# A change to a kernel

A Trainium2 kernel in raw Bass. Each change is traced through the code before it is run; then its result is given, and at the end why.

## The inputs

From the reference program:

~~~python
D_MODEL = 2048
BATCH = 1
SEQ = 256
DEPTH = 1
DEC_BATCH = 8
DEC_SEQ = 4
PAST_LEN = 256
PAGE_SIZE = 128
GDN_HEADS = 8
GDN_DK = 128
GDN_DV = 128
GDN_CONV = 4
GDN_CHUNK = 64
GDN_QK_W = GDN_HEADS * GDN_DK
GDN_V_W = GDN_HEADS * GDN_DV
DSA_HEADS = 8
DSA_KV_HEADS = 2
DSA_HEAD_DIM = 128
IDX_HEADS = 8
IDX_DIM = 64
IDX_SCALE = IDX_HEADS ** -0.5 * IDX_DIM ** -0.5
DSA_TOPK = 256
Q_BLOCK = 128
ROPE_THETA = 500000.0
ROPE_FRACTION = 4
D_FF = 5632
FFN_CONV = 3
NORM_EPS = 1e-6
kernel_name = "hybrid_gdn_dsa_convffn_decode_step"
~~~

The reference program's inputs, by name, type and shape:

~~~text
x_prompt: float32 [1, 256, 2048]
x_sample: float32 [8, 4, 2048]
c_prompt: float32 [1, 2048]
c_sample: float32 [8, 2048]
cache_k: float32 [1, 20, 128, 2, 128]
cache_v: float32 [1, 20, 128, 2, 128]
cache_idx_k: float32 [1, 20, 128, 64]
page_table: int32 [8, 2]
state_gdn: float32 [1, 8, 8, 128, 128]
state_gdn_conv: float32 [1, 8, 3, 3072]
state_ffn_conv: float32 [1, 8, 2, 11264]
w_ada: float32 [1, 2048, 12288]
b_ada: float32 [1, 12288]
g_norm1: float32 [1, 2048]
w_in: float32 [1, 2048, 10328]
w_gdn_conv: float32 [1, 4, 3072]
a_log: float32 [1, 8]
dt_bias: float32 [1, 8]
g_gdn_norm: float32 [1, 128]
w_gdn_out: float32 [1, 1024, 2048]
w_dsa_out: float32 [1, 1024, 2048]
w_o: float32 [1, 2048, 2048]
g_norm2: float32 [1, 2048]
w_up: float32 [1, 2048, 11264]
w_ffn_conv: float32 [1, 3, 11264]
b_ffn_conv: float32 [1, 11264]
w_down: float32 [1, 5632, 2048]
g_final: float32 [2048]
~~~

## The kernel

This version passes the check below. Parts that the changes do not touch are left out, as marked.

~~~python
from contextlib import ExitStack
import numpy as np
import concourse.bass as bass
from concourse import mybir
P = 128
D_MODEL, SEQ, DB, TS = 2048, 256, 8, 4
PAGE, PAST, NPOOL = 128, 256, 20
H, DK, CONV = 8, 128, 4
QH, KV, HD = 8, 2, 128
IH, ID = 8, 64
D_FF, FCONV = 5632, 3
ROPE_THETA, EPS = 500000.0, 1e-6
NS = DB * TS
N = SEQ + NS
NC = 1 + DB
NCP = NC + NC % 2
KT = D_MODEL // P
KS, CT = 4, 2
SLOT = KS * CT * P
RAW, RAW_A = 8, 4
RING, RING_A = 4, 2
QKV_T, Z_T, DSA_T = 3 * H, H, 16
FT = D_FF // P
FC = 4
NCH = FT // FC
HB = 4
LV = 7
# ... lines 28 to 32 left out
HI_F = (FCONV - 1) * DB
# ... lines 34 to 36 left out
V_GF = V_G2 + KT
V_WC = V_GF + KT
V_WF = V_WC + CONV * QKV_T
V_BF = V_WF + FCONV * 2 * FT
V_GN = V_BF + 2 * FT
V_ALL = V_GN + 1
PHASES = [("ada1", 2 * KT // CT * (KT // KS)), ("small", KT // KS), ("qkv", QKV_T // CT * (KT // KS)), ("z", Z_T // CT * (KT // KS)),
          ("dsa", DSA_T // CT * (KT // KS)), ("ada2", 4 * KT // CT * (KT // KS)),
          ("out", (KT // CT) * (2 * (KT // KS) + 2 * (H // KS))), ("wo", KT // CT * (KT // KS)),
          ("ffn", NCH * 2 * FC // CT * (KT // KS) + (NCH - 1) * KT // CT), ("last", KT // CT)]
BASE = {}
_b = 0
for _n, _c in PHASES:
# ... lines 50 to 55 stand in the diff
    c["ident"] = np.eye(P, dtype=f)
    c["ones"] = np.ones((P, P), f)
    j, i = np.meshgrid(np.arange(P), np.arange(P), indexing="ij")
    c["incl"] = (i >= j).astype(f)
    c["lev"] = np.stack([((i >> (l + 1)) == (j >> (l + 1))) & (((i >> l) & 1) == 1) & (((j >> l) & 1) == 0)
                         for l in range(LV)], 1).astype(f)
    js, is_ = np.meshgrid(np.arange(NS), np.arange(NS), indexing="ij")
    same = (js % DB) == (is_ % DB)
    tj, ti = js // DB, is_ // DB
    s = np.zeros((P, 4, NS), f)
# ... lines 66 to 77 left out
    for n, d in enumerate((HD, ID)):
        rot = d // 4
        half = rot // 2
# ... lines 81 to 108 left out
def decoder_step(nc, A, O):
    f32, f32r, i32 = mybir.dt.float32, mybir.dt.float32r, mybir.dt.int32
    ALU, ACT, AX = mybir.AluOpType, mybir.ActivationFunctionType, mybir.AxisListType
    ds = bass.ds
    ctx = ExitStack()
    with ctx:
        base0 = ((nc.sbuf_base + 31) // 32) * 32
        class Place:
            def __init__(self, at):
                self.at = at
            def take(self, name, shape, dt=f32):
                size = 4 * int(np.prod(shape[1:]))
                t = nc.alloc_sbuf_tensor_at(name, shape, dt, offset=self.at)
                self.at += (size + 31) // 32 * 32
                return t
# ... lines 124 to 137 left out
        vec = fixed.take("vec", [P, V_ALL])
        ada = fixed.take("ada", [P, 6 * KT, NC])
# ... lines 140 to 153 left out
        raw = [raw_a[:, r, :, :] for r in range(RAW_A)] + [raw_b[:, r, :, :] for r in range(RAW - RAW_A)]
# ... lines 155 to 157 left out
        pl = Place(rest_at)
# ... lines 159 to 202 left out
        gq = Place(tail_at)
# ... lines 204 to 241 left out
        dt_ = Place(tail_at)
# ... lines 243 to 261 left out
        assert du.at <= dsa_at + DSA_T * N * 4
        p_t = dt_.take("p_t", [P, 3, P])
        pn = dt_.take("pn", [NS, NS])
        pn_t = dt_.take("pn_t", [P, NS])
        o_n = dt_.take("o_n", [P, 2, P])
        o_ns = dt_.take("o_ns", [NS, P])
        rot_t = dt_.take("rot_t", [P, N])
        mp = Place(qkv_at + 2 * 4 * QH * N)
        mix = mp.take("mix_hi", [P, KT, N], f32r)
        mix_lo = mp.take("mix_lo", [P, KT, N], f32r)
# ... lines 272 to 287 stand in the diff
            return ctx.enter_context(nc.semaphore(name))
        raw_in = [sem(f"raw_in{i}") for i in range(RAW)]
        raw_free = [sem(f"raw_free{i}") for i in range(RAW)]
        hi_ready = sem("hi_ready")
        lo_ready, lo_dve = sem("lo_ready"), sem("lo_dve")
        ring_free = sem("ring_free")
        cond_cp = sem("cond_cp")
        cond_done = sem("cond_done")
        grp_free = [sem(f"grp_free{i}") for i in range(4)]
        c_in = sem("c_in")
        const_in, x_in, x_back, out_done = sem("const_in"), sem("x_in"), sem("x_back"), sem("out_done")
        c_ready = sem("c_ready")
        sq_ready, sq_used, ssq_ready, rs_ready = sem("sq_ready"), sem("sq_used"), sem("ssq_ready"), sem("rs_ready")
        h_t, h_hi_ready, h_lo_ready = sem("h_t"), sem("h_hi_ready"), sem("h_lo_ready")
        conv_y, conv_used = sem("conv_y"), sem("conv_used")
        small_done = sem("small_done")
        row_dve, row_act, row_tr = sem("row_dve"), sem("row_act"), sem("row_tr")
        G = {n: sem("gdn_" + n) for n in (
            "sq ssq rowm bc nrm br qk gram kt e d t1 t1t x xs dt t kss ra rt rs u us kend qkd sa S1 ks ssm rb sb o "
            "sin spout ssout dve").split()}
        X = {n: sem("dsa_" + n) for n in (
# ... lines 309 to 322 stand in the diff
        def grp(name, sets, g, i=0, per=0):
            return g % sets, gbase[name][g % sets] + g // sets + i * (per // sets)
        stretches, uses = [], [0] * RAW
        for first, end, size in ((0, BASE["ada2"], RAW), (BASE["ada2"], BASE["out"], RAW_A), (BASE["out"], NSLOTS, RAW)):
            stretches.append((first, end, size, list(uses)))
            for s_ in range(end - first):
                uses[s_ % size] += 1
        def raw_at(name, j, i=0, per=0):
            s_ = BASE[name] + j
            first, _, size, before = next(t for t in stretches if t[0] <= s_ < t[1])
            return (s_ - first) % size, before[(s_ - first) % size] + (s_ - first) // size + i * (per // size)
# ... lines 334 to 345 stand in the diff
            eng.wait_ge(raw_free[r], use + 2)
        GA, XA = 3, 1
        assert (GA * H + XA * QH) * CT == 4 * KT
        def split_at(name, j, i=0, per=0):
            s_ = BASE[name] + j
            return s_ % (RING_A if BASE["ada2"] <= s_ < BASE["out"] else RING), s_ + i * per
        LO_DVE = BASE["small"] // 2
        block = ctx.enter_context(nc.Block())
        @block.sync
        def _(sp):
            def load(r, use, slot):
# ... lines 357 to 362 stand in the diff
                    for r in range(size):
                        if r == RAW_A:
# ... lines 365 to 376 stand in the diff
                sp.dma_start(O["y"][:, k0 * N:k1 * N], x[:, k0:k1, :].rearrange("p k n -> p (k n)")).then_inc(out_done, 16)
            sp.wait_ge(out_done, 16 * (7 + 4))
            sp.wait_ge(G["spout"], 16 * (H + 1))
            sp.wait_ge(G["ssout"], 16 * (H + 1))
        @block.gpsimd
        def _(pool):
            for r in range(RAW):
                pool.sem_inc(raw_free[r], 1)
            pool.sem_inc(ring_free, RING)
            pool.sem_inc(sq_used, 2)
            pool.sem_inc(h_lo_ready, HB)
            def lo(name, j, i=0, per=0):
                r, _ = raw_at(name, j, i, per)
                q, cnt = split_at(name, j, i, per)
                pool.wait_ge(hi_ready, cnt + 1)
                nc.gpsimd.tensor_tensor(rest[r], raw[r], w_hi[q].bitcast(f32), ALU.subtract).then_inc(lo_ready, 1)
            def h_rest(base):
                with pool.Fori(0, KT // HB) as i:
                    for s_ in range(HB):
                        pool.wait_ge(h_hi_ready, i * HB + base + s_ + 1)
                        k = i * HB + s_
                        nc.gpsimd.tensor_tensor(h_lo[:, ds(k, 1), :].rearrange("p k n -> p (k n)"), hf[:, s_, :],
                                                h_hi[:, ds(k, 1), :].rearrange("p k n -> p (k n)").bitcast(f32),
                                                ALU.subtract).then_inc(h_lo_ready, 1)
# ... lines 401 to 405 left out
            nc.gpsimd.tensor_tensor(cact[:, :, 1, :], c_f[:, :, :], cact[:, :, 0, :].bitcast(f32), ALU.subtract).then_inc(c_ready, 1)
# ... lines 407 to 422 left out
        def _(act):
            A_ = nc.scalar.activation
            act.sem_inc(conv_used, 2)
            for g_ in range(4):
                act.sem_inc(grp_free[g_], 1)
            act.dma_start(c_f[:, :, :].rearrange("p k n -> p (k n)"), A["c"]).then_inc(c_in, 16)
            act.dma_start(consts[:, :], A["consts"]).then_inc(const_in, 16)
            act.dma_start(vec[:, :], A["vec"]).then_inc(const_in, 16)
            act.dma_start(heads_v[:, :], A["heads_v"]).then_inc(const_in, 16)
            act.dma_start(x[:, :, :].rearrange("p k n -> p (k n)"), A["x"]).then_inc(x_in, 16)
            act.dma_start(ptab[:, :], A["ptab"]).then_inc(X["load"], 16)
            def hi(name, j, i=0, per=0):
                r, use = raw_at(name, j, i, per)
                q, cnt = split_at(name, j, i, per)
                act.wait_ge(raw_in[r], use * 16 + 16)
                act.wait_ge(ring_free, cnt + 1 + (RING - RING_A if name == "ada2" else 0))
                A_(w_hi[q], raw[r], ACT.Copy).then_inc(hi_ready, 1)
# ... lines 440 to 442 left out
            A_(cact[:, :, 0, :], c_f[:, :, :], ACT.Copy).then_inc(c_ready, 1)
            def squares_of(n, i, s_, tile_done=None, before=0):
                if tile_done is not None:
                    act.wait_ge(tile_done, i * 2 + (before + s_ + 1))
                act.wait_ge(sq_used, i * 2 + n * KT + s_ + 1)
                A_(sq[:, s_, :], x[:, ds(i * 2 + s_, 1), :].rearrange("p k n -> p (k n)"),
                   ACT.Square).then_inc(sq_ready, 1)
            def rms(n):
# ... lines 451 to 455 left out
                A_(rsb[:, :], rsb[:, :], ACT.Exp, scale=-0.5).then_inc(rs_ready, 1)
            def h_round(base):
                with act.Fori(0, KT // HB) as i:
                    for s_ in range(HB):
                        act.wait_ge(h_t, i * HB + base + s_ + 1)
                        A_(h_hi[:, ds(i * HB + s_, 1), :].rearrange("p k n -> p (k n)"), hf[:, s_, :],
                           ACT.Copy).then_inc(h_hi_ready, 1)
# ... lines 463 to 468 left out
            act.wait_ge(const_in, 48)
# ... lines 470 to 474 left out
            act.dma_start(cst[:, :, 0:HI_S], A["gdn_hist"].rearrange("p (t n) -> p t n", t=QKV_T)).then_inc(const_in, 16)
            LA = 4
            def silu_tiles(g, i=0, per=0):
                for c in range(CT):
                    n = g * CT + c
                    t = i * (per * CT) + n
                    act.wait_ge(conv_y, t + 1)
# ... lines 482 to 508 left out
            def z_tiles(g, i=0, per=0):
                bs, _ = grp("z", 2, g)
# ... lines 511 to 540 left out
            def norms(n, m):
# ... lines 542 to 549 left out
                for c in range(3):
                    last = A_(br[:, c, :], bank[4 + c][:, 0:N], ACT.Copy)
# ... lines 552 to 555 left out
            with act.Fori(0, H) as h:
# ... lines 557 to 561 left out
                for l in range(1, LV):
# ... lines 563 to 565 left out
                    A_(x_p[:, :, :].rearrange("p c n -> p (c n)"), bank[4][:, 0:2 * P], ACT.Copy).then_inc(G["xs"], 1)
                    hi("ada2", l + 2, h, 4 * GA)
                for c in range(2):
# ... lines 569 to 571 left out
                    A_(r_p[:, :], bank[6][:, 0:P], ACT.Copy).then_inc(G["rs"], 1)
# ... lines 573 to 575 left out
                    A_(u_p[:, :], bank[6][:, 0:P], ACT.Copy).then_inc(G["us"], 1)
                    hi("ada2", LV + 2 + c, h, 4 * GA)
                act.wait_ge(G["o"], h + 1)
                act.dma_start(O["state_p"][ds(h, 1), :, :].rearrange("h p n -> (h p) n"), st_p[:, :]).then_inc(G["spout"], 16)
# ... lines 580 to 592 left out
            def gather(b, g):
                pid = act.value_load(ptab[0:1, 2 * b + g:2 * b + g + 1], min_val=0, max_val=NPOOL - 1)
                u = ID * (b % 2)
                act.dma_start(ik_c[u:u + ID, b // 2, PAGE * g:PAGE * (g + 1)],
                              A["cik"][ds(pid, 1), :, :].rearrange("s p n -> (s p) n")).then_inc(X["load"], 16)
                act.dma_start(kt_c[:, b, :, PAGE * g:PAGE * (g + 1)],
                              A["ck"][ds(pid, 1), :, :].rearrange("s p (k n) -> (s p) k n", k=KV)).then_inc(X["load"], 16)
                act.dma_start(v_c[:, b, g, :],
                              A["cv"][ds(pid, 1), :, :].rearrange("s p n -> (s p) n")).then_inc(X["load"], 16)
# ... lines 602 to 604 left out
            act.dma_start(O["k"], dsa[:, QH:QH + KV, :].rearrange("p k n -> p (k n)")).then_inc(out_done, 16)
            act.dma_start(O["v"], dsa[:, QH + KV:QH + 2 * KV, :].rearrange("p k n -> p (k n)")).then_inc(out_done, 16)
            act.dma_start(O["ik"], ikk[0:ID, :]).then_inc(out_done, 16)
# ... lines 608 to 612 left out
            A_(vtok_s[0:NS, :], bank[5][0:NS, 0:KV * HD], ACT.Copy).then_inc(X["vtd"], 1)
            for n in range(3 * IH):
                act.wait_ge(X["idx"], n + 1)
# ... lines 616 to 624 left out
            def sparse_head(h, last):
                j0 = 4 * GA * H
# ... lines 627 to 634 left out
                A_(p_t[:, :, :].rearrange("p c n -> p (c n)"), bank[5][:, 0:3 * P], ACT.Copy).then_inc(X["pts"], 1)
# ... lines 636 to 641 left out
            def gate_tiles(which, i, g0):
                bs, _ = grp("out", 4, 4 * g0 + which)
                wait_group(act, "out", 4 * g0 + which, i, 8)
                act.wait_ge(mix_done, i * 2 + g0 + 1)
                for c in range(CT):
                    last = A_(sg[:, which, c, :], bank[2 * bs + c][:, 0:N], ACT.Sigmoid)
                last.then_inc(g_sig, 1)
                act.wait_ge(g_sig, (i * 2 + g0) * 2 + which + 1)
                act.sem_inc(grp_free[bs], 1)
            act.wait_ge(out_done, 16 * 5)
            act.wait_ge(X["end"], QH)
            for j in range(LA):
                hi("out", j)
            def out_body(i, hold=0):
                for g0 in range(2):
                    for j in range(4):
                        hi("out", LA + 12 * g0 + j, i, 24)
                    gate_tiles(0, i, g0)
                    for j in range(4, 8):
                        hi("out", LA + 12 * g0 + j, i, 24)
                    gate_tiles(1, i, g0)
                    for j in range(8, 12):
                        hi("out", LA + 12 * g0 + j, i, 24)
            with act.Fori(0, 4) as i:
                out_body(i)
# ... lines 667 to 672 stand in the diff
                    for s_ in range(2):
                        squares_of(1, (j - 11) // 4, s_, x_done)
            for g in range(6, KT // 2):
                for s_ in range(2):
                    squares_of(1, g, s_, x_done)
# ... lines 678 to 718 stand in the diff
            V = nc.vector
            T_, S_, STT, CP = V.tensor_tensor, V.tensor_scalar, V.scalar_tensor_tensor, V.tensor_copy
            row = lambda a: a.rearrange("p k n -> p (k n)")
            def cond_copy(name, g, sets, i=0, per=0):
                wait_group(dve, name, g, i, per)
                CP(cond_t[:, :], bank[2 * (g % sets)][0:2 * NCP, 0:CT * P]).then_inc(cond_cp, 1)
            def cond_bias(name, g, sets, i=0, per=0):
                n0 = g + (2 * KT // CT if name == "ada2" else 0)
                dve.wait_ge(cond_done, i * per + (n0 + 1))
                t = i * (per * CT) + n0 * CT
                T_(ada[:, ds(t, CT), :], bank[2 * (g % sets) + 1][:, 0:CT * NCP].rearrange("p (c n) -> p c n", c=CT)[:, :, 0:NC],
                   vec[:, ds(t + V_BADA, CT)].unsqueeze(2).to_broadcast([P, CT, NC]), ALU.add).then_inc(grp_free[g % sets], 1)
            dve.sem_inc(mix_done, 1)
            def ada1_pair(first, i=0):
                for g in (first, first + 1):
                    for j in (4 * g + 1, 4 * g + 3):
                        r, _ = raw_at("ada1", j, i, 8)
                        q, n = split_at("ada1", j, i, 8)
                        dve.wait_ge(hi_ready, n + 1)
                        T_(rest[r], raw[r], w_hi[q].bitcast(f32), ALU.subtract).then_inc(lo_dve, 1)
# ... lines 739 to 741 left out
                    if g == 0:
                        dve.wait_ge(const_in, 48)
# ... lines 744 to 751 left out
            def scale_shift(n, sub):
# ... lines 753 to 757 left out
                with dve.Fori(0, KT // HB) as i:
# ... lines 759 to 770 left out
                    for s_ in range(HB):
                        k = i * HB + s_
                        sh = row(ada[:, ds(k + 3 * sub * KT, 1), :])
                        T_(hf[:, s_, SEQ:].rearrange("p (t b) -> p t b", b=DB), ht[:, s_, SEQ:].rearrange("p (t b) -> p t b", b=DB),
                           sh[:, 1:NC].unsqueeze(1).to_broadcast([P, TS, DB]), ALU.add).then_inc(h_t, 1)
# ... lines 776 to 779 left out
            dve.wait_ge(const_in, 64)
            def conv(psum, c, src, y, st, tile, tap0, taps, hist, ntile, keep):
                CP(src[:, c, taps - 1:taps - 1 + SEQ], psum[:, 0:SEQ])
                CP(row(st[:, ds(tile, 1), hist:hist + NS]), psum[:, SEQ:N])
                dve.drain()
                for w_ in range(taps):
                    wc = vec[:, ds(tile + (tap0 + w_ * ntile), 1)]
                    sp_ = src[:, c, w_:w_ + SEQ]
                    ss_ = row(st[:, ds(tile, 1), DB * w_:DB * w_ + NS])
                    if w_ == 0:
                        S_(y[:, c, 0:SEQ], sp_, wc, None, ALU.mult)
                        S_(y[:, c, SEQ:], ss_, wc, None, ALU.mult)
                        CP(row(keep[:, ds(tile, 1), :]), src[:, c, SEQ:SEQ + taps - 1])
                    else:
                        STT(y[:, c, 0:SEQ], sp_, wc, y[:, c, 0:SEQ], ALU.mult, ALU.add)
                        last = STT(y[:, c, SEQ:], ss_, wc, y[:, c, SEQ:], ALU.mult, ALU.add)
                    if w_ < taps - 1:
                        dve.drain()
                return last
            bs, _ = grp("small", 1, 0)
# ... lines 800 to 805 left out
            dve.sem_inc(grp_free[bs], 1)
            dve.sem_inc(small_done, 1)
            with dve.Fori(0, 6) as i:
                for g in range(2):
                    bs, _ = grp("qkv", 2, g)
                    wait_group(dve, "qkv", g, i, 2)
                    for c in range(CT):
                        t = i * 4 + 2 * g + c
                        dve.wait_ge(conv_used, t + 1)
                        conv(bank[2 * bs + c], c, cin, cy, cst, t, V_WC, CONV, HI_S, QKV_T, cpt).then_inc(conv_y, 1)
                    dve.drain()
                    dve.sem_inc(grp_free[bs], 1)
# ... lines 818 to 838 left out
            with dve.Fori(0, 4) as i:
                for g in range(2):
                    bs, _ = grp("dsa", 2, g)
                    wait_group(dve, "dsa", g, i, 2)
                    for c in range(CT):
                        last = CP(row(dsa[:, ds(i * 4 + 2 * g + c, 1), :]), bank[2 * bs + c][:, 0:N])
# ... lines 845 to 861 left out
            with dve.Fori(0, H) as h:
# ... lines 863 to 899 left out
                for l in range(1, LV):
# ... lines 901 to 928 left out
                    w_ = 4 if l < LV - 1 else 2
# ... lines 930 to 998 left out
            def accumulate(n):
                dve.wait_ge(X["rel"], n + 1)
                h_ = n % IH
                if n < 2 * IH:
                    out_, in_, w_ = sc_p[:, n // IH, :], rel[:, n % 2, 0:SEQ], iw_t[:, n // IH, h_:h_ + 1]
                else:
                    out_, in_, w_ = sc_s[:, :], rel[0:NS, n % 2, :], iw_s[:, h_:h_ + 1]
# ... lines 1006 to 1011 left out
            sets = [(sc_p[:, 0, :], wk_p[:, 0, :], top8[:, 0, :]), (sc_p[:, 1, :], wk_p[:, 1, :], top8[:, 1, :]),
# ... lines 1013 to 1041 left out
            s_, w_, t8 = sets[2]
# ... lines 1043 to 1072 left out
            with dve.Fori(0, QH) as h:
# ... lines 1074 to 1112 left out
                dve.sem_inc(X["end"], 1)
            dve.wait_ge(out_done, 16 * 5)
            with dve.Fori(0, 4) as i:
                for g0 in range(2):
                    for which in range(2):
                        bs, _ = grp("out", 4, 4 * g0 + 2 + which)
# ... lines 1119 to 1122 left out
                        dve.drain()
                        dve.sem_inc(grp_free[bs], 1)
                    for c in range(CT):
                        T_(mt[:, c, :], mt[:, c, :], sg[:, 1, c, :], ALU.add)
                    dve.drain()
                    for c in range(CT):
                        CP(row(mix[:, ds(i * 4 + 2 * g0 + c, 1), :]), mt[:, c, :])
                    dve.drain()
                    for c in range(CT):
                        k = i * 4 + 2 * g0 + c
# ... lines 1133 to 1206 stand in the diff
                    k = i * 2 + s_
                    xt = row(x[:, ds(k, 1), :])
                    last = STT(xt, xt, vec[:, ds(k + V_GF, 1)], rsb[:, :], ALU.mult, ALU.mult)
                dve.drain()
                dve.sem_inc(y_ready, 1)
        @block.tensor
        def _(pe):
            MM = nc.tensor.matmul
            row = lambda a: a.rearrange("p k n -> p (k n)")
            def tr(out, in_, n):
                return nc.tensor.transpose(out, in_, ident[0:n, 0:n])
            def wait_rest(name, j, i, per):
                _, cnt = split_at(name, j, i, per)
# ... lines 1220 to 1225 left out
            def cond(name, g, sets, s_, i=0, per=0):
                j = 4 * g + s_
                if s_ == 0:
                    n0 = g + (2 * KT // CT if name == "ada2" else 0)
                    pe.wait_ge(cond_cp, i * per + (n0 + 3 - sets))
                r, _ = raw_at(name, j, i, 4 * per)
# ... lines 1232 to 1238 left out
                for k in range(KS):
                    last = MM(out[0:NCP, 0:CT * P], cact[:, s_ * KS + k, 0, :], rest[r][:, k, :],
                              start=False, stop=(s_ * KS + k == KT - 1))
                    if k == 0:
                        last.then_inc(ring_free, 1)
                last.then_inc(raw_free[r], 1)
            def turn(name, g, sets, i=0, per=0):
                n0 = g + (2 * KT // CT if name == "ada2" else 0)
                bs, cnt = grp(name, sets, g, i, per)
                pe.wait_ge(cond_cp, i * per + (n0 + 3))
                pe.wait_ge(grp_free[bs], cnt + 1)
                for c in range(CT):
                    last = MM(bank[2 * bs + 1][:, c * NCP:(c + 1) * NCP], cond_t[:, c * P:(c + 1) * P],
                              cv["fold"][0:2 * NCP, :], start=True, stop=True)
                last.then_inc(cond_done, 1)
            def slot(name, j, hi_of, lo_of, banks, first, last_, i=0, per=0):
                r, _ = raw_at(name, j, i, per)
                q, cnt = split_at(name, j, i, per)
                pe.wait_ge(hi_ready, cnt + 1)
                for k in range(KS):
                    for c in range(CT):
                        w_ = w_hi[q][:, k, c * P:(c + 1) * P]
                        MM(banks[c][:, 0:N], w_, hi_of(k), start=(first and k == 0), stop=False)
                        ins = MM(banks[c][:, 0:N], w_, lo_of(k), start=False, stop=False)
                wait_rest(name, j, i, per)
                for k in range(KS):
                    for c in range(CT):
                        ins = MM(banks[c][:, 0:N], rest[r][:, k, c * P:(c + 1) * P], hi_of(k),
                                 start=False, stop=(last_ and k == KS - 1))
# ... lines 1268 to 1274 stand in the diff
                for s_ in range(nslots):
# ... lines 1276 to 1281 stand in the diff
            def norm_part(n, s_, i=0):
                pe.wait_ge(sq_ready, 2 * i + (n * KT + s_ + 1))
                MM(bank[7][:, 0:N], ones, sq[:, s_ % 2, :], start=(s_ == 0), stop=(s_ == KT - 1)).then_inc(sq_used, 1)
            def norm_end(n):
                pe.wait_ge(sq_used, (n + 1) * KT + 2)
                pe.sem_inc(ssq_ready, 1)
            pe.wait_ge(c_ready, 2)
            def ada1_pair(first, i=0):
                for g in (first, first + 1):
                    for s_ in range(KT // KS):
# ... lines 1292 to 1294 left out
                    if g == 0:
                        pe.wait_ge(const_in, 48)
# ... lines 1297 to 1314 left out
            for g in (DSA_T // CT - 2, DSA_T // CT - 1):
                bs, cnt = grp("dsa", 2, g)
                pe.wait_ge(grp_free[bs], cnt + 2)
            for m, bk in ((0, 2), (3, 3)):
                for c in range(3):
                    w_ = P if c < 2 else NS
# ... lines 1321 to 1423 left out
            for c in range(3):
                w_ = P if c < 2 else NS
# ... lines 1426 to 1428 left out
            for n in range(3 * IH):
# ... lines 1430 to 1441 left out
                ins.then_inc(X["idx"], 1)
            pe.wait_ge(X["rel"], 3 * IH)
            MM(bank[2][:, 0:N], rotm[:, 0, :], dsa[:, 0, :], start=True, stop=True).then_inc(X["rotq"], 1)
            with pe.Fori(0, QH) as h:
# ... lines 1446 to 1455 left out
                MM(bank[2][:, 0:N], rotm[:, 0, :], row(dsa[:, ds((h + 1) & (QH - 1), 1), :]), start=True, stop=True).then_inc(X["rotq"], 1)
# ... lines 1457 to 1484 left out
            pe.wait_ge(X["end"], QH)
            oh, ol = (lambda k: og_hi[:, k, :]), (lambda k: og_lo[:, k, :])
            dh, dl = (lambda k: do_hi[:, k, :]), (lambda k: do_lo[:, k, :])
            with pe.Fori(0, 4) as i:
                for g0 in range(2):
                    j = 12 * g0
                    group("out", 4, 4 * g0, j, 4, hh, hl, i, 8, 24)
                    group("out", 4, 4 * g0 + 1, j + 4, 4, hh, hl, i, 8, 24)
                    group("out", 4, 4 * g0 + 2, j + 8, 2, oh, ol, i, 8, 24)
                    group("out", 4, 4 * g0 + 3, j + 10, 2, dh, dl, i, 8, 24)
            pe.wait_ge(mix_done, KT // CT + 1)
            mh, ml = (lambda k: mix[:, k, :]), (lambda k: mix_lo[:, k, :])
            for g in range(KT // CT):
                group("wo", 3, g, 4 * g, 4, mh, ml)
                for s_ in range(CT * g - CT, CT * g):
                    if s_ >= 0:
                        norm_part(1, s_)
# ... lines 1502 to 1528 stand in the diff
    k, c = w.shape
    a = w.reshape(k // (KS * P), KS, P, c // (CT * P), CT * P)
    return a.transpose(3, 0, 2, 1, 4).reshape(c // (CT * P), k // (KS * P), P, SLOT)
def feature_major(a):
    t, f = a.shape
    return np.ascontiguousarray(a.reshape(t, f // P, P).transpose(2, 1, 0))
def columns(v):
    return v.reshape(-1, P).T
def kernel(**inputs):
    import concourse.bacc as bacc
    from concourse.bass_utils import run_bass_kernel_spmd
    I = {k: np.asarray(v) for k, v in inputs.items()}
# ... lines 1541 to 1548 left out
    half = 2 * KT // CT
# ... lines 1550 to 1556 left out
    up, dn = slots_of(I["w_up"][0], None), slots_of(I["w_down"][0], None)
# ... lines 1558 to 1563 left out
    stream = np.concatenate([parts[n] for n, _ in PHASES])
# ... lines 1565 to 1567 left out
    A = {
# ... lines 1569 to 1619 left out
~~~

## The check

Each version is built for the chip and then run in the instruction-level simulator with its race detector on. The run must end, and the outputs must be finite and agree with the reference within bounds. A version can fail by a data race, a semaphore race, a deadlock, NaN or inf, wrong values, a read of memory that it has not written, or a refusal by the build. The simulator fills memory that was never written with NaN and refuses most reads of bytes that still belong to an earlier tile.

## Change 1, to the kernel above

~~~diff
--- before.py
+++ after.py
@@ -50,6 +50,26 @@
     BASE[_n] = _b
     _b += _c
 NSLOTS = _b
+SUPERS = ((0, 4), (4, 4), (8, 3))
+_b = BASE["ffn"]
+for _n, (_c, _k) in enumerate(SUPERS):
+    BASE[f"up{_n}"] = _b
+    _b += _k * 2 * FC // CT * (KT // KS)
+    BASE[f"dn{_n}"] = _b
+    _b += _k * (KT // CT)
+assert _b == NSLOTS
+def ffn_slots():
+    per, up_of = 4 * (KT // KS) + KT // CT, (0, KT // KS, 2 * (KT // KS) + KT // CT, 3 * (KT // KS) + KT // CT)
+    out = []
+    for first, count in SUPERS:
+        for c in range(first, first + count):
+            for q in range(4):
+                at = BASE["ffn"] + (q * (KT // KS) if c == 0 else per * c - KT // CT + up_of[q])
+                out += [at + k for k in range(KT // KS)]
+        for m in range(KT // CT):
+            for c in range(first, first + count):
+                out.append(BASE["last"] + m if c == NCH - 1 else BASE["ffn"] + per * c + 3 * KT // CT + m)
+    return out
 def constants():
     f = np.float32
     c = {}
@@ -272,16 +292,16 @@
         sg = mp.take("sg", [P, 2, CT, N])
         mt = mp.take("mt", [P, CT, N])
         fp = Place(np_.at)
-        act_f = fp.take("act_f", [P, CT, N])
-        act_hi = fp.take("act_hi", [P, 2, FC, N], f32r)
-        act_lo = fp.take("act_lo", [P, 2, FC, N], f32r)
-        fst = fp.take("fst", [P, 2 * FT, HI_F + NS])
+        act_hi = fp.take("act_hi", [P, 4 * FC, N], f32r)
+        act_lo = fp.take("act_lo", [P, 4 * FC, N], f32r)
+        y_g = fp.take("y_g", [P, CT, N])
+        y_v = fp.take("y_v", [P, CT, N])
+        ftl = fp.take("ftl", [P, 2 * FT, HI_F])
         fpt = fp.take("fpt", [P, 2 * FT, FCONV - 1])
-        fin = fp.take("fin", [P, CT, FCONV - 1 + SEQ])
-        fy = fp.take("fy", [P, CT, N])
-        fsil = fp.take("fsil", [P, CT, N])
-        dtmp = fp.take("dtmp", [P, NS])
-        for q_ in (pl, gq, dt_, mp, fp):
+        fh = Place(max(fp.at, mp.at))
+        hcx = fh.take("hcx", [P, 2 * FT, NS])
+        htmp = fh.take("htmp", [P, 2 * FT, DB])
+        for q_ in (pl, gq, dt_, mp, fp, fh):
             assert q_.at <= nc.sbuf_usable_end, (q_.at, nc.sbuf_usable_end)
         bank = [ctx.enter_context(nc.psum_tensor(f"bank{i}", [P, 512], f32)) for i in range(8)]
         def sem(name):
@@ -309,14 +329,16 @@
             "load rot rotd clr sw vt vtd idx rel acc newk topk q rotq s m p pn pt ptm pts o on ot end outd ikn").split()}
         g_sig, mix_done = sem("g_sig"), sem("mix_done")
         x_done = sem("x_done")
-        sil_done, act_ready, down_done = sem("sil_done"), sem("act_ready"), sem("down_done")
+        tap_done, tap_used, y_done, sil_done = sem("tap_done"), sem("tap_used"), sem("y_done"), sem("sil_done")
+        act_done, act_hi_done, act_ready, down_done = sem("act_done"), sem("act_hi_done"), sem("act_ready"), sem("down_done")
+        hist_in, hist_z = sem("hist_in"), sem("hist_z")
         y_ready = sem("y_ready")
         used = [0] * 4
         gbase = {}
         for name, groups, sets in (("ada1", 2 * KT // CT, 2), ("small", 1, 1), ("qkv", QKV_T // CT, 2), ("z", Z_T // CT, 2),
                                    ("dsa", DSA_T // CT, 2), ("ada2", 4 * KT // CT, 1),
                                    ("out", 4 * (KT // CT), 4), ("wo", KT // CT, 3),
-                                   ("ffn", NCH * 2 * FC // CT + (NCH - 1) * KT // CT, 4), ("last", KT // CT, 3)):
+                                   ("up0", 16, 2), ("dn0", 8, 2), ("up1", 16, 2), ("dn1", 8, 2), ("up2", 12, 2), ("dn2", 8, 2)):
             gbase[name] = list(used)
             for s_ in range(sets):
                 used[s_] += (groups - s_ + sets - 1) // sets
@@ -334,12 +356,9 @@
         def wait_group(eng, name, g, i=0, per=0):
             if name == "out":
                 j, per_j = 12 * (g // 4) + (3, 7, 9, 11)[g % 4], 3 * per
-            elif name == "ffn":
-                n, m = divmod(g - 4, 12)
-                j = 4 * g + 3 if g < 4 else 16 + 24 * n + (3, 7, 8, 9, 10, 11, 12, 13, 14, 15, 19, 23)[m]
-                per_j = 2 * per
-            elif name == "last":
-                j, per_j = g, per
+            elif name[:2] == "dn":
+                k = SUPERS[int(name[2])][1]
+                j, per_j = k * g + k - 1, k * per
             else:
                 j, per_j = 4 * g + 3, 4 * per
             r, use = raw_at(name, j, i, per_j)
@@ -357,6 +376,9 @@
                 sp.wait_ge(raw_free[r], use + 1)
                 sp.dma_start(raw[r].rearrange("p k c -> p (k c)"),
                              A["stream"][ds(slot, 1), :, :].rearrange("s p n -> (s p) n")).then_inc(raw_in[r], 16)
+            def load_one(r, use, at):
+                sp.wait_ge(raw_free[r], use + 1)
+                sp.dma_start(raw[r].rearrange("p k c -> p (k c)"), A["stream"][at, :, :]).then_inc(raw_in[r], 16)
             for n, (first, end, size, before) in enumerate(stretches):
                 peel = 0
                 if n == 2:
@@ -365,12 +387,16 @@
                             sp.wait_ge(X["end"], QH)
                         load(r, before[r], first + r)
                     peel = 1
+                    end = BASE["ffn"]
                 loops = (end - first) // size
                 with sp.Fori(peel, loops) as i:
                     for r in range(size):
                         load(r, i + before[r], i * size + (first + r))
                 for r in range(end - first - loops * size):
                     load(r, before[r] + loops, first + loops * size + r)
+            for j, at in enumerate(ffn_slots()):
+                r, use = raw_at("ffn", j)
+                load_one(r, use, at)
             for part in range(4):
                 k0, k1 = part * KT // 4, (part + 1) * KT // 4
                 sp.wait_ge(y_ready, k1 // 2)
@@ -667,6 +693,8 @@
             bs, _ = grp("out", 4, 4 * (KT // CT) - 1)
             wait_group(act, "out", 4 * (KT // CT) - 1)
             act.dma_start(x[:, :, :].rearrange("p k n -> p (k n)"), A["x"]).then_inc(x_back, 16)
+            act.wait_ge(hist_z, 1)
+            act.dma_start(hcx[:, :, 0:HI_F], A["ffn_hist"].rearrange("p (t n) -> p t n", t=2 * FT)).then_inc(hist_in, 16)
             for j in range(LA, 32):
                 hi("wo", j)
                 if j >= 11 and j % 4 == 3:
@@ -678,41 +706,62 @@
             rms(1)
             for j in range(LA):
                 hi("ffn", j)
-            act.dma_start(fst[:, :, 0:HI_F], A["ffn_hist"].rearrange("p (t n) -> p t n", t=2 * FT)).then_inc(const_in, 16)
             h_round(KT)
-            def ffn_silu(c0, i):
-                for c in range(CT):
-                    t = i * FC + c0 + c
-                    act.wait_ge(conv_y, QKV_T + i * FC + c0 + c + 1)
-                    A_(fsil[:, c, :], fy[:, c, :], ACT.Silu,
-                       bias=vec[:, ds(t + V_BF, 1)]).then_inc(sil_done, 1)
-            for j in range(4):
-                hi("ffn", LA + j)
-            ffn_silu(0, 0)
-            for j in range(4, 12):
-                hi("ffn", LA + j)
-            ffn_silu(2, 0)
-            for j in range(12, 16):
-                hi("ffn", LA + j)
-            with act.Fori(0, NCH - 1) as i:
-                for j in range(4):
-                    hi("ffn", 16 + LA + j, i, 24)
-                ffn_silu(0, i + 1)
-                for j in range(4, 20):
-                    hi("ffn", 16 + LA + j, i, 24)
-                ffn_silu(2, i + 1)
-                for j in range(20, 24):
-                    hi("ffn", 16 + LA + j, i, 24)
-            for j in range(LA, KT // CT):
-                hi("last", j)
-                if j >= 5:
-                    for s_ in range(2):
-                        squares_of(2, j - 5, s_, down_done, (NCH - 1) * KT)
-            for g in range(3, KT // 2):
-                for s_ in range(2):
-                    squares_of(2, g, s_, down_done, (NCH - 1) * KT)
-            act.dma_start(O["ffn_tail_s"].rearrange("p (t n) -> p t n", t=2 * FT), fst[:, :, NS:]).then_inc(out_done, 16)
+            AC = ACT.Copy
+            def taps(name, g, y, t, i=0, per=0):
+                bs, _ = grp(name, 2, g)
+                wait_group(act, name, g, i, per)
+                for c in range(CT):
+                    A_(y[:, c, 0:SEQ], bank[2 * bs + c][:, 0:SEQ], AC, scale=vec[:, ds(t + (c + V_WF + (FCONV - 1) * 2 * FT), 1)])
+                for c in range(CT):
+                    A_(fpt[:, ds(t + c, 1), :].rearrange("p k n -> p (k n)"), bank[2 * bs + c][:, SEQ - FCONV + 1:SEQ], AC)
+                    last = A_(ftl[:, ds(t + c, 1), :].rearrange("p k n -> p (k n)"), bank[2 * bs + c][:, N - HI_F:N], AC)
+                last.then_inc(tap_done, 1)
+            def silu_pair(p, t):
+                act.wait_ge(y_done, p + 1)
+                act.wait_ge(act_done, p + 1)
+                for c in range(CT):
+                    last = A_(bank[4 + c][:, 0:N], y_g[:, c, :], ACT.Silu, bias=vec[:, ds(t + (c + V_BF), 1)])
+                last.then_inc(sil_done, 1)
+            def act_round(p, at):
+                act.wait_ge(act_done, p + 2)
+                for c in range(CT):
+                    last = A_(act_hi[:, ds(at + c, 1), :].rearrange("p k n -> p (k n)"), bank[6 + c][:, 0:N], AC)
+                last.then_inc(act_hi_done, 1)
+            for j in range(LA, 8):
+                hi("ffn", j)
+            for n, (first, count) in enumerate(SUPERS):
+                up = f"up{n}"
+                with act.Fori(0, count) as i:
+                    for half in range(2):
+                        g, j = 2 * half, 8 + 8 * half
+                        p, t = i * 2 + (2 * first + half), i * FC + (FC * first + CT * half)
+                        taps(up, g, y_g, t, i, 4)
+                        hi(up, j, i, 16)
+                        hi(up, j + 1, i, 16)
+                        silu_pair(p, t)
+                        hi(up, j + 2, i, 16)
+                        hi(up, j + 3, i, 16)
+                        taps(up, g + 1, y_v, t + FT, i, 4)
+                        hi(up, j + 4, i, 16)
+                        hi(up, j + 5, i, 16)
+                        act_round(p, i * FC + CT * half)
+                        hi(up, j + 6, i, 16)
+                        hi(up, j + 7, i, 16)
+                if n < len(SUPERS) - 1:
+                    with act.Fori(0, count) as i:
+                        for j in range(8, 16):
+                            hi(f"dn{n}", j, i, 8)
+            act.wait_ge(tap_done, 4 * NCH)
+            act.dma_start(O["ffn_tail_s"], ftl[:, :, :].rearrange("p t n -> p (t n)")).then_inc(out_done, 16)
             act.dma_start(O["ffn_tail_p"], fpt[:, :, :].rearrange("p t n -> p (t n)")).then_inc(out_done, 16)
+            k = SUPERS[-1][1]
+            for m in range(KT // CT):
+                for j in range(8 + k * m, min(8 + k * m + k, k * KT // CT)):
+                    hi("dn2", j)
+                act.wait_ge(down_done, (len(SUPERS) - 1) * (KT // CT) + m + 1)
+                for s_ in range(CT):
+                    squares_of(2, m, s_)
             rms(2)
         @block.vector
         def _(dve):
@@ -1133,74 +1182,90 @@
                         T_(row(mix_lo[:, ds(k, 1), :]), mt[:, c, :], row(mix[:, ds(k, 1), :]).bitcast(f32), ALU.subtract)
                     dve.drain()
                     dve.sem_inc(mix_done, 1)
-            def residual(psum, t, gate_tile, tmp):
-                xt, gt = row(x[:, ds(t, 1), :]), row(ada[:, ds(gate_tile, 1), :])
-                STT(xt[:, 0:SEQ], psum[:, 0:SEQ], gt[:, 0:1], xt[:, 0:SEQ], ALU.mult, ALU.add)
-                T_(tmp.rearrange("p (t b) -> p t b", b=DB), psum[:, SEQ:N].rearrange("p (t b) -> p t b", b=DB),
-                   gt[:, 1:NC].unsqueeze(1).to_broadcast([P, TS, DB]), ALU.mult)
-                dve.drain()
-                return T_(xt[:, SEQ:], xt[:, SEQ:], tmp, ALU.add)
+            V.memset(hcx[:, :, HI_F:], 0.0)
+            dve.drain()
+            dve.sem_inc(hist_z, 1)
+            def residual(bs, t, gate_tile):
+                tb = lambda a: a.rearrange("p (t b) -> p t b", b=DB)
+                for c in range(CT):
+                    xt, gt = row(x[:, ds(t + c, 1), :]), row(ada[:, ds(gate_tile + (t + c), 1), :])
+                    STT(xt[:, 0:SEQ], bank[2 * bs + c][:, 0:SEQ], gt[:, 0:1], xt[:, 0:SEQ], ALU.mult, ALU.add)
+                for c in range(CT):
+                    gt, ps = row(ada[:, ds(gate_tile + (t + c), 1), :]), bank[2 * bs + c][:, SEQ:N]
+                    T_(tb(ps), tb(ps), gt[:, 1:NC].unsqueeze(1).to_broadcast([P, TS, DB]), ALU.mult)
+                dve.drain()
+                for c in range(CT):
+                    xt = row(x[:, ds(t + c, 1), :])
+                    T_(xt[:, SEQ:], xt[:, SEQ:], bank[2 * bs + c][:, SEQ:N], ALU.add)
+                dve.drain()
             dve.wait_ge(x_back, 16)
+            dve.wait_ge(hist_in, 16)
+            h_old, h_new = hcx[:, :, 0:DB], hcx[:, :, DB:HI_F]
+            wf = lambda w_: vec[:, V_WF + w_ * 2 * FT:V_WF + (w_ + 1) * 2 * FT].unsqueeze(2).to_broadcast([P, 2 * FT, DB])
+            T_(htmp[:, :, :], h_new, wf(1), ALU.mult)
+            T_(h_old, h_old, wf(0), ALU.mult)
+            dve.drain()
+            T_(h_new, h_new, wf(0), ALU.mult)
+            T_(h_old, h_old, htmp[:, :, :], ALU.add)
             for g in range(KT // CT):
                 bs, _ = grp("wo", 3, g)
                 wait_group(dve, "wo", g)
-                for c in range(CT):
-                    t = 2 * g + c
-                    residual(bank[2 * bs + c], t, t + 2 * KT, mt[:, c, 0:NS]).then_inc(x_done, 1)
-                dve.drain()
+                residual(bs, 2 * g, 2 * KT)
                 dve.sem_inc(grp_free[bs], 1)
+                dve.sem_inc(x_done, 2)
+            dve.sem_inc(act_done, 1)
+            dve.sem_inc(sil_done, 1)
+            dve.sem_inc(act_hi_done, 1)
             scale_shift(1, 1)
             dve.drain()
-            V.memset(fin[:, :, 0:FCONV - 1], 0.0)
-            dve.wait_ge(const_in, 80)
-            def ffn_gate(g, idx, half, i, per):
-                bs, _ = grp("ffn", 4, g)
-                wait_group(dve, "ffn", g, idx, per)
-                for c in range(CT):
-                    t = i * FC + 2 * half + c
-                    conv(bank[2 * bs + c], c, fin, fy, fst, t, V_WF, FCONV, HI_F, 2 * FT, fpt)
-                    dve.drain()
-                    dve.sem_inc(conv_y, 1)
+            def taps(name, g, y, t, n_tap, i, per):
+                bs, _ = grp(name, 2, g)
+                ps = lambda c: bank[2 * bs + c]
+                w_of = lambda c, w_: vec[:, ds(t + (c + V_WF + w_ * 2 * FT), 1)]
+                wait_group(dve, name, g, i, per)
+                for c in range(CT):
+                    STT(y[:, c, SEQ:], ps(c)[:, SEQ:N], w_of(c, 2), row(hcx[:, ds(t + c, 1), :]), ALU.mult, ALU.add)
+                dve.wait_ge(tap_done, n_tap)
+                for c in range(CT):
+                    STT(y[:, c, 1:SEQ], ps(c)[:, 0:SEQ - 1], w_of(c, 1), y[:, c, 1:SEQ], ALU.mult, ALU.add)
+                dve.drain()
+                for c in range(CT):
+                    STT(y[:, c, SEQ + DB:], ps(c)[:, SEQ:N - DB], w_of(c, 1), y[:, c, SEQ + DB:], ALU.mult, ALU.add)
+                for c in range(CT):
+                    STT(y[:, c, 2:SEQ], ps(c)[:, 0:SEQ - 2], w_of(c, 0), y[:, c, 2:SEQ], ALU.mult, ALU.add)
+                dve.drain()
+                for c in range(CT):
+                    STT(y[:, c, SEQ + 2 * DB:], ps(c)[:, SEQ:N - 2 * DB], w_of(c, 0), y[:, c, SEQ + 2 * DB:], ALU.mult, ALU.add)
+                dve.drain()
                 dve.sem_inc(grp_free[bs], 1)
-            def ffn_val(g, idx, half, i, per):
-                bs, _ = grp("ffn", 4, g)
-                wait_group(dve, "ffn", g, idx, per)
-                for c in range(CT):
-                    t = i * FC + 2 * half + c
-                    dve.wait_ge(sil_done, t + 1)
-                    conv(bank[2 * bs + c], c, fin, fy, fst, t + FT, V_WF, FCONV, HI_F, 2 * FT, fpt)
-                    dve.drain()
-                    STT(act_f[:, c, :], fy[:, c, :], vec[:, ds(t + FT + V_BF, 1)], fsil[:, c, :], ALU.add, ALU.mult)
-                dve.drain()
-                dve.sem_inc(grp_free[bs], 1)
-                dst = (i & 1) * FC + 2 * half
-                ah = act_hi[:, :, :, :].rearrange("p a c n -> p (a c) n")[:, ds(dst, CT), :]
-                al = act_lo[:, :, :, :].rearrange("p a c n -> p (a c) n")[:, ds(dst, CT), :]
-                CP(ah, act_f[:, :, :])
-                dve.drain()
-                T_(al, act_f[:, :, :], ah.bitcast(f32), ALU.subtract)
+            def up_pair(name, half, first, i):
+                p, t = i * 2 + (2 * first + half), i * FC + (FC * first + CT * half)
+                at = i * FC + CT * half
+                dve.wait_ge(sil_done, p + 1)
+                taps(name, 2 * half, y_g, t, p * 2 + 1, i, 4)
+                dve.sem_inc(y_done, 1)
+                taps(name, 2 * half + 1, y_v, t + FT, p * 2 + 2, i, 4)
+                dve.wait_ge(sil_done, p + 2)
+                dve.wait_ge(act_hi_done, p + 1)
+                for c in range(CT):
+                    last = STT(bank[6 + c][:, 0:N], y_v[:, c, :], vec[:, ds(t + (c + FT + V_BF), 1)], bank[4 + c][:, 0:N], ALU.add, ALU.mult)
+                dve.drain()
+                dve.sem_inc(act_done, 1)
+                dve.wait_ge(act_hi_done, p + 2)
+                for c in range(CT):
+                    T_(row(act_lo[:, ds(at + c, 1), :]), bank[6 + c][:, 0:N], row(act_hi[:, ds(at + c, 1), :]).bitcast(f32), ALU.subtract)
                 dve.drain()
                 dve.sem_inc(act_ready, 1)
-            def ffn_down(name, sets, g, idx, per):
+            for n, (first, count) in enumerate(SUPERS):
+                with dve.Fori(0, count) as i:
+                    for half in range(2):
+                        up_pair(f"up{n}", half, first, i)
                 for m in range(KT // CT):
-                    bs, _ = grp(name, sets, g + m)
-                    wait_group(dve, name, g + m, idx, per)
-                    for c in range(CT):
-                        residual(bank[2 * bs + c], 2 * m + c, 2 * m + c + 5 * KT, dtmp[:, :])
-                        dve.drain()
-                        dve.sem_inc(down_done, 1)
+                    bs, _ = grp(f"dn{n}", 2, m)
+                    wait_group(dve, f"dn{n}", m)
+                    residual(bs, 2 * m, 5 * KT)
                     dve.sem_inc(grp_free[bs], 1)
-            ffn_gate(0, 0, 0, 0, 0)
-            ffn_val(1, 0, 0, 0, 0)
-            ffn_gate(2, 0, 1, 0, 0)
-            ffn_val(3, 0, 1, 0, 0)
-            with dve.Fori(0, NCH - 1) as i:
-                ffn_gate(4, i, 0, i + 1, 12)
-                ffn_val(5, i, 0, i + 1, 12)
-                ffn_down("ffn", 4, 6, i, 12)
-                ffn_gate(14, i, 1, i + 1, 12)
-                ffn_val(15, i, 1, i + 1, 12)
-            ffn_down("last", 3, 0, 0, 0)
+                    dve.sem_inc(down_done, 1)
             dve.wait_ge(rs_ready, 3)
             with dve.Fori(0, KT // 2) as i:
                 for s_ in range(2):
@@ -1268,7 +1333,7 @@
                         if k == 0 and c == 0:
                             ins.then_inc(ring_free, 1)
                 ins.then_inc(raw_free[r], 1)
-            def group(name, sets, g, j0, nslots, hi_t, lo_t, i=0, per_g=0, per_j=0, norm=None):
+            def group(name, sets, g, j0, nslots, hi_t, lo_t, i=0, per_g=0, per_j=0, norm=None, chunk=None):
                 bs, cnt = grp(name, sets, g, i, per_g)
                 banks = (bank[2 * bs], bank[2 * bs + 1])
                 pe.wait_ge(grp_free[bs], cnt + 1)
@@ -1276,6 +1341,8 @@
                     if norm is not None:
                         pe.wait_ge(h_lo_ready, norm * KT + HB + (s_ + 1) * KS)
                         pe.wait_ge(h_hi_ready, norm * KT + (s_ + 1) * KS)
+                    if chunk is not None:
+                        pe.wait_ge(act_ready, 2 * (chunk + s_) + 2)
                     slot(name, j0 + s_, lambda k: hi_t(s_ * KS + k), lambda k: lo_t(s_ * KS + k), banks,
                          s_ == 0, s_ == nslots - 1, i, per_j)
             hh, hl = (lambda k: h_hi[:, k, :]), (lambda k: h_lo[:, k, :])
@@ -1502,27 +1569,27 @@
             for s_ in range(KT - CT, KT):
                 norm_part(1, s_)
             norm_end(1)
-            def down(name, sets, g, j, chunk, i, per_g, per_j):
-                pe.wait_ge(act_ready, chunk * 2 + 2)
-                par = (chunk & 1) * FC
-                ah = act_hi[:, :, :, :].rearrange("p a c n -> p (a c) n")
-                al = act_lo[:, :, :, :].rearrange("p a c n -> p (a c) n")
-                for m in range(KT // CT):
-                    group(name, sets, g + m, j + m, 1, lambda k: row(ah[:, ds(par + k, 1), :]), lambda k: row(al[:, ds(par + k, 1), :]),
-                          i, per_g, per_j)
-                    for s_ in range(CT * m - 2 * CT, CT * m - CT):
-                        if name == "last" and s_ >= 0:
-                            norm_part(2, s_)
-            for g in range(4):
-                group("ffn", 4, g, 4 * g, 4, hh, hl, norm=None if g else 1)
-            with pe.Fori(0, NCH - 1) as i:
-                group("ffn", 4, 4, 16, 4, hh, hl, i, 12, 24)
-                group("ffn", 4, 5, 20, 4, hh, hl, i, 12, 24)
-                down("ffn", 4, 6, 24, i, i, 12, 24)
-                group("ffn", 4, 14, 32, 4, hh, hl, i, 12, 24)
-                group("ffn", 4, 15, 36, 4, hh, hl, i, 12, 24)
-            down("last", 3, 0, 0, NCH - 1, 0, 0, 0)
-            for s_ in range(KT - 2 * CT, KT):
+            ah, al = (lambda k: act_hi[:, k, :]), (lambda k: act_lo[:, k, :])
+            for n, (first, count) in enumerate(SUPERS):
+                up, dn = f"up{n}", f"dn{n}"
+                if n == 0:
+                    for g in range(4):
+                        group(up, 2, g, 4 * g, 4, hh, hl, norm=None if g else 1)
+                peel = 1 if n == 0 else 0
+                with pe.Fori(0, count - peel) as i:
+                    for g in range(4):
+                        group(up, 2, g + 4 * peel, 4 * g + 16 * peel, 4, hh, hl, i, 4, 16)
+                if n < len(SUPERS) - 1:
+                    with pe.Fori(0, KT // CT // 2) as i:
+                        for m in range(2):
+                            group(dn, 2, m, count * m, count, ah, al, i, 2, 2 * count, chunk=first)
+                else:
+                    for m in range(KT // CT):
+                        group(dn, 2, m, count * m, count, ah, al, chunk=first)
+                        for s_ in range(CT * m - CT, CT * m):
+                            if s_ >= 0:
+                                norm_part(2, s_)
+            for s_ in range(KT - CT, KT):
                 norm_part(2, s_)
             norm_end(2)
 def slots_of(w, tiles):
~~~

### Trace

1. Hunks in order.
- `SUPERS`, `up0..dn2` bases, `ffn_slots()`: a new order over the same ffn stream slots.
- Buffers: `act_hi/act_lo` become [P,16,N]; `y_g`, `y_v`, `ftl`, `hcx`, `htmp` are new; `fst`, `fin`, `fy`, `fsil`, `dtmp`, `act_f` go.
- Semaphores `tap_done`, `tap_used`, `y_done`, `act_done`, `act_hi_done`, `hist_in`, `hist_z` are added; `gbase` gains six names with 2 sets each.
- `wait_group`: a `dn` branch.
- sync: the looped stretch stops at `BASE["ffn"]`, then `load_one` per slot.
- scalar: history DMA, `taps`, `silu_pair`, `act_round`, and new `hi` schedules for up and dn.
- vector: `hcx` setup, new `residual`, `taps`, `up_pair`.
- tensor: `chunk` wait in `group`, super loops, `norm_part(2, ..)` inside dn2.

2. Slot counts. up0 has 4·4·4=64 slots and dn0 4·8=32; up1 and dn1 the same; up2 has 48 and dn2 24. The sum is 264. The old count is ffn 11·2·4/2·4+10·8=256, plus last 8, which is 264. The assert holds, and `ffn_slots()` emits 44·4+88=264 entries.

3. Is the history carry right? `hcx[:, :, 0:8]` becomes h0·w0+h1·w1 and `8:16` becomes h1·w0, while 16:32 are zeroed by the memset. Token 0 needs w0·h0+w1·h1+w2·x0 and token 1 needs w0·h1+w1·x0+w2·x1. `taps` adds w1 from offset DB and w0 from 2·DB, so the sums match. The drain before `T_(h_new, h_new, wf(0), ..)` separates it from the `htmp` read. The DMA is held by `hist_z` and its reader by `hist_in`. This closes.

4. Are operands legal? `T_(tb(ps), tb(ps), gt..)` writes fp32 PSUM with one PSUM input. The product STT takes `y_v` from SBUF and `bank[4 + c]` from PSUM, and `act_lo` takes bank 6 plus SBUF. The Trainium skill's PSUM page allows one PSUM tensor input per VectorE instruction, so each fits.

5. Are banks 4 to 7 ordered? `silu_pair(p)` waits `act_done >= p+1`, the product of p-1 (one seed increment). DVE waits `sil_done >= p+2` before reading bank 4 and `act_hi_done >= p+1` before rewriting bank 6. ACT waits `act_done >= p+2` before reading it, and DVE waits `act_hi_done >= p+2` before the low part. At p=0 the seeds meet the first waits, and ACT's own increments cannot come earlier because they need `y_done` or `act_done` from DVE. At p=21 the values are 22 and 23, still consistent.

6. Do ACT and DVE share the group's bank in `taps`? ACT reads `bank[2 * bs + c][:, 0:SEQ]` after `wait_group`; DVE reads `ps(c)[:, SEQ:N]` after the same `wait_group`, ahead of `dve.wait_ge(tap_done, n_tap)`. For `y_g` nothing printed orders these two reads. The Trainium skill's PSUM page says that colliding reads of one bank and quadrant by two engines raise an error as well. This is an exposure that depends on timing, and it stays open; no data is written by either access to that bank.

7. Does the up phase progress? ACT runs eight `hi` slots ahead. `hi` for absolute slot S waits `ring_free >= S+1`, with 4 seeded by Pool and one increment per slot from PE, so PE must have reached the low matmuls of S-4. In a middle trip, `hi(up, 12)` needs slot 8, the first of group 2, which needs `grp_free` for set 0; DVE gives that after `taps` on group 0, and ACT has already done its part. `hi(up, 14)` needs slot 10. No circle appears.

8. The up-to-dn turn: in the last half of up0, `hi` 20 and 21 are dn0 slots 4 and 5 and need dn0 slots 0 and 1. These wait `act_ready >= 2` and 4, already given. `act_round` comes next, then slots 6 and 7 need dn0 slots 2 and 3, whose last `act_ready` of 8 follows `act_round`. For up2, slots 0 and 1 need 18 and 20, available after pair 19. The `hi` of dn0 covers 8..39, ending at up1 slot 7. The turn holds.

9. Does dn2 progress? ACT has issued dn2 slots 0..7 on entering this loop:
`for j in range(8 + k * m, min(8 + k * m + k, k * KT // CT)): hi("dn2", j)`, then `wait_ge(down_done, 16+m+1)`, then `squares_of(2, m, s_)`.
With k=3 and m=0, j is 8, 9, 10. Slot 8 needs PE at slot 4, slot 9 at slot 5, and slot 10 at slot 6. Each group has three slots, so slots 3..5 are group 1 and slot 6 opens group 2.

10. What does PE do before group 2? After group m it runs `for s_ in range(CT * m - CT, CT * m)`. For m=0 both indices are negative. For m=1, s_ is 0 and 1, so `norm_part(2, 0)` waits `sq_ready >= 33`. Norms 0 and 1 supplied 32 increments. Number 33 comes from `squares_of(2, 0, 0)`, which stands on ACT after `hi("dn2", 10)`.

11. Numerically, with B = `BASE["dn2"]`: after group 1 PE has released slots up to B+5, so `ring_free` is 4+B+6 = B+10. `hi("dn2", 10)` waits for B+11. PE is held at `sq_ready` 33 and ACT at `ring_free` B+11; each needs the other. Could another increment arrive? Pool seeds only RING, and every printed PE path gives one per slot. The `ada2` extra raises a wait value alone. `norm_end` comes later. The circle stands.

12. Comparison with wo, for the counting: squares of group 0 follow `hi("wo", 11)`, which needs slot 7, the last slot of group 1, before `norm_part(1, 0)`. That fits exactly; dn2 is one slot further, so the counting rule is not misread.

13. Remaining places. `down_done` reaches 16+m+1 one per group, `x_done` gets 2 per group, and `out_done` still totals 11 DMAs. The space total cannot be formed since the bases are left out; the asserts cover `fh`.

14. Weighing: step 6 is possible on some schedules, while step 11 holds on every schedule, since it follows from program order and counts alone. The forecast is a halt in dn2, with ACT waiting on `ring_free` and PE on `sq_ready`.

Verdict before the run: it deadlocks (chance of passing: 4 in 100).

### Result

The version failed with a data race.

~~~text
PsumBankConflict: PSUM bank conflict (core 0): DVE READ(bank0) and the earlier Activation READ(bank0) both use PSUM bank 0, partitions 0-31, and nothing orders them: the earlier instruction is Activation instruction #928 and engine DVE is only synchronized with Activation instructions through #923.
Prior Instruction I-2869 : ACT Activation out=[dt.float32@y_g_158_set:[[576, 128], [1, 256]]] in=[dt.float32@bank0_set:[[512, 128], [1, 256]], 0, dt.float32@vec_50_set:R[Activation_tmp_2867][[593, 128], [1, 1]], 0] func=ActivationFunctionType.Copy 
Current Instruction I-5923 : DVE TensorScalarPtr out=[dt.float32@y_g_158_set+256:[[576, 128], [1, 32]]] in=[dt.float32@bank0_set+256:[[512, 128], [1, 32]], dt.float32@vec_50_set:R[DVE_tmp_5930][[593, 128], [1, 1]], dt.float32@hcx_162_set:R[DVE_tmp_5936][[2816, 128], [1, 32]]] op0=AluOpType.mult reverse0=False op1=AluOpType.add reverse1=False apply_transpose=False is_tensor_scalar_addr=False is_scalar_tensor_tensor=True is_tensor_tensor_scan=False negate_second_output=False 
~~~

## Trying a fix

Step 6 found it: Activation instruction #928 is the `y_g` copy of `bank0` columns 0-255, and DVE, synchronized only through #923, reads columns 256-287 before `wait_ge(tap_done, n_tap)`. That wait must come first. The patch also breaks step 11's separate dn2 circle.

~~~diff
--- before.py
+++ after.py
@@ -1224,7 +1224,7 @@
                 w_of = lambda c, w_: vec[:, ds(t + (c + V_WF + w_ * 2 * FT), 1)]
                 wait_group(dve, name, g, i, per)
+                dve.wait_ge(tap_done, n_tap)
                 for c in range(CT):
                     STT(y[:, c, SEQ:], ps(c)[:, SEQ:N], w_of(c, 2), row(hcx[:, ds(t + c, 1), :]), ALU.mult, ALU.add)
-                dve.wait_ge(tap_done, n_tap)
                 for c in range(CT):
                     STT(y[:, c, 1:SEQ], ps(c)[:, 0:SEQ - 1], w_of(c, 1), y[:, c, 1:SEQ], ALU.mult, ALU.add)
@@ -1587,8 +1587,8 @@
                     for m in range(KT // CT):
                         group(dn, 2, m, count * m, count, ah, al, chunk=first)
-                        for s_ in range(CT * m - CT, CT * m):
+                        for s_ in range(CT * m - 2 * CT, CT * m - CT):
                             if s_ >= 0:
                                 norm_part(2, s_)
-            for s_ in range(KT - CT, KT):
+            for s_ in range(KT - 2 * CT, KT):
                 norm_part(2, s_)
             norm_end(2)
~~~

`tap_done` is raised on ACT's last read of both banks, so every DVE read in `taps` now follows them, and ACT needs nothing new from DVE. In dn2, `hi` for slot 10 + 3m needs slot 6 + 3m, in group m + 2, and PE now asks for the squares of pair m after that group. The tail takes tiles 12 to 15, so the count stays 16. Hazards in left-out buffer overlaps or Pool loops remain the risk. Chance of passing: 77 in 100.

The patched version passed the check.

The run confirms that the patched version passes, with the first DVE tap held behind `tap_done`; it was not run on a chip. The earlier wait cures the reported race. It gives up the overlap of the token taps with ACT's copies of the same group. The `norm_part` hunk was not run alone, and no run showed the dn2 circle, so that hunk rests on the count.

## Why change 1 failed

The deciding rule is in the Trainium skill's PSUM page: ScalarE and VectorE may not access one bank and quadrant at once, reads against reads included, and disjoint columns do not help. `wait_group` orders each engine after PE, not the two against each other.

Before the change only DVE read these banks, in `conv`, and ACT's `ffn_silu` read `fy` from SBUF after `conv_y`.

On hardware the fault is real too, wherever the two reads overlap in time. With the two streams made to overlap, that page measured `PSUM_COLLISION` on 20/20 executes for such a pair of reads, with colliding readers mostly getting wrong data.

The trace in hindsight. Step 6 found the exact pair, then left it as "an exposure that depends on timing", and step 14 ranked it below the later circle as "possible on some schedules". The false assumption was that lucky timing could spare the version in this check. The check's race detector asks whether a wait orders the pair, and none does. Both engines leave `wait_group` on the same event, in every `up_pair`, and `up0` comes before `dn2`. So step 14's forecast of a halt in `dn2` was wrong for this run. Step 6's remark that "no data is written" to the bank settles nothing: colliding reads mostly return wrong values.

Steps 9 to 11 recount correctly, but that deadlock was not run, since the race stopped the version first. The patched version does not have it: ACT still issues slot 10 before the squares of group 0, but PE now reaches slot 6, in group 2, before `norm_part(2, 0)`.

To carry over. When a change lets ScalarE and VectorE both access one PSUM bank in the same quadrant after the same matmul wait, check that a semaphore orders the two accesses, reads or writes, disjoint columns or not. An unordered pair in an early phase is reported before a certain deadlock in a later one.
